# A change to a kernel

A Trainium2 kernel in Tile for eight cores. Each change is traced through the code before it is run; then its result is given, and at the end why.

## The inputs

From the reference program:

~~~python
D_MODEL = 1024
BATCH = 1
SEQ = 512
DEPTH = 1
N_MEM = 256
GRID_W = 64
EPS = 1e-6
ATT_HEADS = 8
ATT_KV_HEADS = 2
ATT_HEAD_DIM = 64
ATT_Q_DIM = ATT_HEADS * ATT_HEAD_DIM
ATT_KV_DIM = ATT_KV_HEADS * ATT_HEAD_DIM
ATT_BLOCK = 128
ROPE_THETA = 10000.0
ROPE_PAIRS_PER_AXIS = ATT_HEAD_DIM // 4
HG_HEADS = 4
HG_HEAD_K = 128
HG_HEAD_V = 128
HG_KEY_DIM = HG_HEADS * HG_HEAD_K
HG_VAL_DIM = HG_HEADS * HG_HEAD_V
HG_CHUNK = 32
MIX_WIDTH = ATT_Q_DIM + HG_VAL_DIM
IN_SPLITS = (ATT_Q_DIM, ATT_KV_DIM, ATT_KV_DIM, HG_KEY_DIM, HG_KEY_DIM, HG_KEY_DIM, HG_VAL_DIM, HG_VAL_DIM)
N_IN = ATT_Q_DIM + 2 * ATT_KV_DIM + 3 * HG_KEY_DIM + 2 * HG_VAL_DIM
X_HEADS = 4
X_HEAD_DIM = D_MODEL // X_HEADS
D_FF = 2816
CONV_W = 3
kernel_name = "hymba_axial_gqa_hgrn2_sandwich_convffn"
_drawn_inputs = setup_float32
def setup_float32(seed: int = 0) -> dict:
    key = jax.random.key(0)
    ks = jax.random.split(key, 22)
    f32 = jnp.float32
    L = DEPTH
    def nrm(k, shape, scale):
        return jax.random.normal(k, shape, f32) * scale
    def gain(k, shape):
        return 1.0 + nrm(k, shape, 0.05)
    return {
        "x": nrm(ks[0], (BATCH, SEQ, D_MODEL), 1.0),
        "mem": nrm(ks[1], (BATCH, N_MEM, D_MODEL), 1.0),
        "pre_mix_g": gain(ks[2], (L, D_MODEL)),
        "w_in": nrm(ks[3], (L, D_MODEL, N_IN), D_MODEL ** -0.5),
        "q_norm_g": gain(ks[4], (L, ATT_HEAD_DIM)),
        "k_norm_g": gain(ks[5], (L, ATT_HEAD_DIM)),
        "hg_lb": nrm(ks[6], (2, L + 1, HG_KEY_DIM), 0.5),
        "hg_out_norm_g": gain(ks[7], (L, HG_HEAD_V)),
        "w_out": nrm(ks[8], (L, MIX_WIDTH, D_MODEL), MIX_WIDTH ** -0.5),
        "post_mix_g": gain(ks[9], (L, D_MODEL)),
        "pre_x_g": gain(ks[10], (L, D_MODEL)),
        "mem_norm_g": gain(ks[11], (L, D_MODEL)),
        "w_xq": nrm(ks[12], (L, D_MODEL, D_MODEL), D_MODEL ** -0.5),
        "w_xkv": nrm(ks[13], (L, D_MODEL, 2 * D_MODEL), D_MODEL ** -0.5),
        "w_xo": nrm(ks[14], (L, D_MODEL, D_MODEL), D_MODEL ** -0.5),
        "post_x_g": gain(ks[15], (L, D_MODEL)),
        "pre_ffn_g": gain(ks[16], (L, D_MODEL)),
        "w_up": nrm(ks[17], (L, D_MODEL, 2 * D_FF), D_MODEL ** -0.5),
        "conv_w": nrm(ks[18], (L, CONV_W, 2 * D_FF), CONV_W ** -0.5),
        "conv_b": nrm(ks[19], (L, 2 * D_FF), 0.02),
        "w_down": nrm(ks[20], (L, D_FF, D_MODEL), D_FF ** -0.5),
        "post_ffn_g": gain(ks[21], (L, D_MODEL)),
    }
def setup_float32(seed=0):
    import zlib
    import numpy as np
    out = dict(_drawn_inputs(seed))
    spreads = {}
    factors = {'q_norm_g': 8.0, 'k_norm_g': 8.0, 'conv_b': 4.099, 'hg_lb': 2.879}
    for name, (base, spread) in spreads.items():
        noise = np.random.default_rng([zlib.crc32(name.encode()), seed]).standard_normal(out[name].shape)
        drawn = base * np.exp(spread * noise) if base else spread * noise
        out[name] = jnp.asarray(drawn.astype(out[name].dtype))
    for name, factor in factors.items():
        out[name] = (out[name] * factor).astype(out[name].dtype)
    return out
def setup_inputs():
    return {k: jnp.asarray(v).astype(jnp.bfloat16) for k, v in setup_float32(0).items()}
~~~

## The kernel

This version passes the check below.

~~~python
import numpy as np
import ml_dtypes
from concourse import mybir
import concourse.bass as bass
from concourse.kernels.custom_comms.mesh import tile_mesh_allgather_device, tile_mesh_alltoall_device
AF = mybir.ActivationFunctionType
ALU = mybir.AluOpType
AX = mybir.AxisListType
BF = mybir.dt.bfloat16
F32 = mybir.dt.float32
GROUPS = [list(range(8))]
EPS = 1e-6
LEVELS = (256, 128, 64, 32, 16, 8, 4, 2, 1)
def input_shard_spec():
    return {
        "mem": (None, "hbm", None),
        "w_xq": (None, None, ("core_a", "core_b")),
        "w_xo": (None, ("core_a", "core_b"), None),
        "hg_lb": (None, None, ("core_a", "core_b", "hbm")),
    }
def _constants():
    p = np.arange(128)
    ident = np.eye(128, dtype=np.float32)
    rot = np.zeros((128, 128), np.float32)
    for i in range(0, 128, 2):
        rot[i + 1, i] = -1.0
        rot[i, i + 1] = 1.0
    shift = np.zeros((128, 64), np.float32)
    shift[64 + np.arange(64), np.arange(64)] = 1.0
    bd = (p[:, None] // 64 == p[None, :] // 64).astype(np.float32) / 64.0
    pair = (p[:, None] % 64 == p[None, :] % 64).astype(np.float32)
    masks = []
    for b in (8, 4, 2, 1):
        same = p[:, None] // (2 * b) == p[None, :] // (2 * b)
        masks.append((same & (p[:, None] // b != p[None, :] // b)).astype(np.float32))
    masks.append(ident)
    cb = np.concatenate([ident, shift, bd] + masks, axis=1).astype(ml_dtypes.bfloat16)
    t = np.arange(512)
    inv = np.power(np.float32(10000.0), -np.arange(16, dtype=np.float32) / np.float32(16)).astype(np.float32)
    ang = np.concatenate([(t // 64)[:, None].astype(np.float32) * inv, (t % 64)[:, None].astype(np.float32) * inv], axis=1)
    rep = (p % 64) // 2
    cos = np.cos(ang)[:, rep].T.astype(np.float32)
    sin = np.sin(ang)[:, rep].T.astype(np.float32)
    parity = (p[:, None] // 64 == (np.arange(8)[None, :] % 2)).astype(np.float32)
    cf = np.concatenate([rot, pair, cos, sin, ident], axis=1).astype(np.float32)
    return cb, cf, parity
def kernel(tc, ins, outs):
    nc = tc.nc
    sy, ve, sc, gp, te = nc.sync, nc.vector, nc.scalar, nc.gpsimd, nc.tensor
    cb_np, cf_np, par_np = _constants()
    cb_d = nc.inline_tensor(cb_np, name="cb_const")
    cf_d = nc.inline_tensor(cf_np, name="cf_const")
    par_d = nc.inline_tensor(par_np, name="par_const")
    pid = sy.partition_id()
    pid_p = gp.partition_id()
    with tc.sbuf_pool(name="sb", bufs=1) as sb, tc.psum_pool(name="ps", bufs=1) as ps:
        sc.preload_act_table_set("natural_log_exp_and_others")
        def mm(name="mm"):
            return ps.tile([128, 512], F32, name=name, tag="mm", bufs=5)
        def trp(name="tr"):
            return ps.tile([128, 8, 128], BF, name=name, tag="tr", bufs=2)
        xx = sb.tile([128, 2, 4, 1024], BF, name="xx", tag="big16")
        xt, xs = xx[:, 0], xx[:, 1]
        xr = ins["x"][0].rearrange("(i p) d -> p i d", p=128)
        w_in = ins["w_in"][0].rearrange("(k p) n -> p k n", p=128)
        cb = sb.tile([128, cb_np.shape[1]], BF, name="cb")
        galA = sb.tile([8, 128], BF, name="galA")
        sy.dma_start(out=cb[:, 0:128], in_=cb_d[:, 0:128])
        sy.dma_start(out=xt[:, 0, :], in_=xr[:, 0, :])
        sy.dma_start(out=galA[:], in_=ins["pre_mix_g"][0].rearrange("(k p) -> k p", p=128))
        galB = sb.tile([2, 128], BF, name="galB")
        for d in range(2):
            sy.dma_start(out=galB[:, d * 64:d * 64 + 64], in_=ins["hg_lb"][d])
        for i in range(1, 4):
            sy.dma_start(out=xt[:, i, :], in_=xr[:, i, :])
        LR = sb.tile([128, 9, 2, 512], BF, name="LR", tag="LR")
        L, R = {}, {}
        for bi, b in enumerate(LEVELS):
            L[b] = LR[:, bi, 0]
            R[b] = LR[:, bi, 1]
        gall = sb.tile([128, 128], BF, name="gall")
        gp.memset(gall[:], 0.0)
        def after(op, dep, kind=mybir.DependencyClass.NoSync):
            tc.add_manual_dep(op.ins, dep.ins.name, mybir.DependencyInfo(kind, mybir.DependencyReason.DATA))
        def zero_level(bi, dep=None):
            op = gp.memset(LR[:, bi].rearrange("p a t -> p (a t)").bitcast(F32), 0.0)
            if dep is not None:
                after(op, dep)
        gp.dma_start(out=gall[33:34, 0:64], in_=ins["q_norm_g"][0:1, :])
        gp.dma_start(out=gall[33:34, 64:128], in_=ins["k_norm_g"][0:1, :])
        gp.dma_start(out=gall[32:33, :], in_=ins["hg_out_norm_g"][0:1, :])
        for i, nm in ((8, "mem_norm_g"), (16, "pre_x_g"), (36, "pre_ffn_g")):
            gall_op = gp.dma_start(out=gall[i:i + 8, :], in_=ins[nm][0].rearrange("(k p) -> k p", p=128))
        for bi in (8, 0, 1):
            zero_level(bi, gall_op)
        hw = sb.tile([128, 8192], BF, name="hw", tag="hw")
        xT = hw[:, 0:4096].rearrange("p (k t) -> p k t", k=8)
        Wa = hw[:, 4096:5632].rearrange("p (k t) -> p k t", k=8)
        Wv = hw[:, 5632:7168].rearrange("p (k t) -> p k t", k=8)
        Wc = hw[:, 7168:8192].rearrange("p (k t) -> p k t", k=8)
        sy.dma_start(out=Wa[:, :, 0:64], in_=w_in[:, :, bass.ds(pid * 64 + 1280, 64)])
        sy.dma_start(out=Wa[:, :, 64:128], in_=w_in[:, :, bass.ds(pid * 64 + 1792, 64)])
        sy.dma_start(out=Wc[:, :, 0:64], in_=w_in[:, :, bass.ds(pid * 64, 64)])
        sy.dma_start(out=Wc[:, :, 64:128], in_=w_in[:, :, bass.ds((pid // 4) * 64 + 512, 64)])
        sy.dma_start(out=Wa[:, :, 128:192], in_=w_in[:, :, bass.ds(pid * 64 + 768, 64)])
        sy.dma_start(out=Wv[:, :, 0:128], in_=w_in[:, :, bass.ds((pid // 2) * 128 + 2304, 128)])
        sy.dma_start(out=Wv[:, :, 128:192], in_=w_in[:, :, bass.ds((pid // 4) * 64 + 640, 64)])
        sy.dma_start(out=cb[:, 128:], in_=cb_d[:, 128:])
        cf = sb.tile([128, cf_np.shape[1]], F32, name="cf")
        sy.dma_start(out=cf[:], in_=cf_d[:])
        par = sb.tile([128, 1], F32, name="par")
        sy.dma_start(out=par[:], in_=par_d[:, bass.ds(pid, 1)])
        memt = sb.tile([128, 1024], BF, name="memt", tag="tb", bufs=3)
        sy.dma_start(out=memt[:], in_=ins["mem"][0])
        w_xkv = ins["w_xkv"][0].rearrange("(k p) n -> p k n", p=128)
        memw = sb.tile([128, 9216], BF, name="memw", tag="memw")
        wk = memw[:, 0:2048].rearrange("p (k n) -> p k n", k=8)
        wv = memw[:, 2048:4096].rearrange("p (k n) -> p k n", k=8)
        wq = memw[:, 4096:6144].rearrange("p (k n) -> p k n", k=8)
        wo = memw[:, 6144:8192].rearrange("p (k n) -> p k n", k=2)
        sy.dma_start(out=wq, in_=ins["w_xq"][0].rearrange("(k p) n -> p k n", p=128))
        sy.dma_start(out=wk, in_=w_xkv[:, :, bass.ds((pid // 2) * 256, 256)])
        sy.dma_start(out=wv, in_=w_xkv[:, :, bass.ds((pid // 2) * 256 + 1024, 256)])
        sy.dma_start(out=wo, in_=ins["w_xo"][0].rearrange("(k p) n -> p k n", p=128))
        whg = sb.tile([128, 8, 512], BF, name="whg", tag="whg")
        sy.dma_start(out=whg[:], in_=w_in[:, :, 2816:3328])
        wout = sb.tile([128, 8, 1024], BF, name="wout", tag="wout")
        w_out = ins["w_out"][0].rearrange("(k p) n -> p k n", p=128)
        for i in range(4):
            sy.dma_start(out=wout[:, 2 * i:2 * i + 2], in_=w_out[:, 2 * i:2 * i + 2])
        xown = sb.tile([128, 512], BF, name="xown")
        for h in range(2):
            sy.dma_start(out=xown[h * 64:h * 64 + 64, :], in_=ins["x"][0][bass.ds(pid * 64, 64), h * 512:h * 512 + 512])
        gb = sb.tile([128, 3, 512], BF, name="gb")
        for j, nm in enumerate(("post_mix_g", "post_x_g", "post_ffn_g")):
            for h in range(2):
                sy.dma_start(out=gb[h * 64:h * 64 + 64, j, :], in_=ins[nm][0:1, h * 512:h * 512 + 512].partition_broadcast(64))
        ident = cb[:, 0:128]
        bd = cb[:, 192:320]
        masks = [cb[:, 320 + 128 * i:448 + 128 * i] for i in range(5)]
        rot = cf[:, 0:128]
        pair = cf[:, 128:256]
        cos = cf[:, 256:768]
        sin = cf[:, 768:1280]
        identf = cf[:, 1280:1408]
        ones = sb.tile([128, 512], BF, name="ones")
        ve.memset(ones[:], 1.0)
        o128 = sb.tile([128, 128], BF, name="o128")
        ve.memset(o128[:], 1.0 / 128.0)
        mhalf = sb.tile([128, 8], F32, name="mhalf")
        ve.memset(mhalf[:], -0.5)
        epst = sb.tile([128, 1], F32, name="epst")
        ve.memset(epst[:], EPS)
        E1 = sb.tile([128, 512], BF, name="E1")
        ve.memset(E1[:], 1.0)
        def tf(name):
            return sb.tile([128, 512], F32, name=name, tag="tf", bufs=6)
        order = tc.manual_schedule(engines={mybir.EngineType.PE, mybir.EngineType.Activation, mybir.EngineType.DVE})
        order.__enter__()
        ss = sb.tile([128, 4], F32, name="ss")
        mv = sb.tile([128, 4], F32, name="mv")
        rs = sb.tile([128, 4], F32, name="rs")
        rsb = sb.tile([128, 3, 4], BF, name="rsb")
        zp = mm("zp")
        for _ in range(5):
            te.matmul(zp[:], lhsT=ones[:, 0:128], rhs=ones[:], start=True, stop=True, skip_group_check=True)
        gpsA = ps.tile([128, 8], BF, name="gpsA", tag="tr", bufs=2)
        te.transpose(gpsA[:], galA[:], ident[0:8, 0:8])
        gtA = sb.tile([128, 8], F32, name="gtA")
        gtB = sb.tile([128, 8], BF, name="gtB")
        ve.tensor_copy(gtA[:], gpsA[:])
        ve.tensor_copy(gtB[:], gpsA[:])
        gpsB = ps.tile([128, 2], BF, name="gpsB", tag="mm", bufs=5)
        te.transpose(gpsB[:], galB[:], ident[0:2, 0:2])
        gtL = sb.tile([128, 2], F32, name="gtL")
        ve.tensor_copy(gtL[:], gpsB[:])
        lbm = sb.tile([128, 8], F32, name="lbm")
        ve.tensor_tensor(lbm[:, 0:1], gtL[:, 0:1], gtL[:, 1:2], ALU.max)
        ve.tensor_scalar(lbm[:, 1:3], gtL[:, 0:2], lbm[:, 0:1], None, ALU.subtract)
        def sq_x(i):
            junk = sb.tile([128, 1024], BF, name="junk", tag="tb", bufs=3)
            sc.activation(junk[:], xt[:, i, :], AF.Square, accum_out=ss[:, i:i + 1])
        def ev_x(i, tp):
            ve.tensor_copy(xT[:, :, i * 128:i * 128 + 128], tp[:])
        VA = sb.tile([128, 4, 192], BF, name="VA")
        vps = []
        def v_mm(i2):
            vp = mm("vp")
            for i1 in range(2):
                i = i2 * 2 + i1
                for k in range(8):
                    te.matmul(vp[:, i1 * 192:i1 * 192 + 192], lhsT=xT[:, k, i * 128:i * 128 + 128], rhs=Wv[:, k, :], start=k == 0, stop=k == 7)
            vps.append(vp)
        def v_ev(i):
            sc.mul(VA[:, i, :], vps[i // 2][:, (i % 2) * 192:(i % 2) * 192 + 192], rs[:, i:i + 1])
        V = VA[:, :, 0:128]
        AVd = sb.tile([128, 4, 2, 64], BF, name="AVd")
        Es, dfs = {}, {}
        EBIG = (256, 128, 64, 32)
        f, w = slice(0, 64), slice(64, 128)
        def lv_df(b, eng):
            n = 256 // b
            Dv = D[:].rearrange("p (n h b) -> p n h b", h=2, b=b)
            df = tf("df")
            dv = df[:].rearrange("p (n h b) -> p n h b", h=2, b=b)
            ref = Dv[:, :, 1, 0:1].to_broadcast([128, n, b])
            eng.tensor_tensor(dv[:, :, 0, :], ref, Dv[:, :, 0, :], ALU.subtract)
            dfs[b] = df
            return eng.tensor_tensor(dv[:, :, 1, :], Dv[:, :, 1, :], ref, ALU.subtract)
        def lv_exp(b, js=None):
            if b in EBIG:
                E = EE[:, EBIG.index(b)]
            else:
                E = sb.tile([128, 512], BF, name="E", tag="E", bufs=4)
            Es[b] = E
            if b >= 128:
                for j in (range(256 // b) if js is None else js):
                    m = j * 2 * b + b
                    c = m // 128 - 1
                    sc.activation(E[:, m - b:m], D[:, m - b:m], AF.Exp, bias=D[:, m:m + 1], scale=-1.0)
                    sc.activation(E[:, m:m + b], D[:, m:m + b], AF.Exp, bias=nD[:, c:c + 1], scale=1.0)
            else:
                sc.activation(E[:], dfs[b][:], AF.Exp)
        def lv_op(b, which, eng):
            def v(t):
                return t.rearrange("p (n h b) -> p n h b", h=2, b=b)
            E = E1 if b == 1 else Es[b]
            dst, src, part, half = {"Lf": (L, K, f, 0), "Lw": (L, K, w, 1), "Rf": (R, Q, f, 1), "Rw": (R, Q, w, 0)}[which]
            eng.tensor_tensor(v(dst[b])[part, :, half, :], v(E[:])[part, :, half, :], v(src[:])[part, :, half, :], ALU.mult)
        def lv_ops(b, pool=""):
            for which in ("Lf", "Lw", "Rf", "Rw"):
                lv_op(b, which, gp if which in pool.split() else ve)
        ops_ = ps.tile([128, 512], F32, name="ops", tag="acc", bufs=1)
        ams = {}
        send1 = sb.tile([128, 8, 64], BF, name="send1")
        zrow = send1[0:1].rearrange("p r j -> p (r j)")
        ve.memset(zrow, 0.0)
        def gram(b):
            gpz = mm("gpz")
            for i in range(4):
                s0 = i * 128
                te.matmul(gpz[:, s0:s0 + 128], lhsT=(L[b] if b else K)[:, s0:s0 + 128], rhs=(R[b] if b else Q)[:, s0:s0 + 128], start=True, stop=True)
            ams[b] = gpz
        def mask(b):
            Am = sb.tile([128, 4, 128], BF, name="Am", tag="Am", bufs=3)
            bi = (8, 4, 2, 1, 0).index(b)
            ve.tensor_tensor(Am[:], ams[b][:].rearrange("p (i t) -> p i t", i=4), masks[bi].unsqueeze(1).to_broadcast([128, 4, 128]), ALU.mult)
            ams[b] = Am
        def addv(b):
            for i in range(4):
                te.matmul(ops_[:, i * 128:i * 128 + 128], lhsT=V[:, i, :], rhs=ams[b][:, i, :], start=False, stop=False, skip_group_check=True)
        def warm(dst, n):
            for _ in range(n):
                te.matmul(dst[:], lhsT=ones[:, 0:128], rhs=ones[:], start=True, stop=True, skip_group_check=True)
        def fold(out, w, n, k0=0, k1=8):
            ve.tensor_tensor(out, w, gtB[:, k0:k1].unsqueeze(2).to_broadcast([128, k1 - k0, n]), ALU.mult)
        rbp = mm("rbp")
        for i in range(4):
            tp = trp()
            for k in range(8):
                te.transpose(tp[:, k, :], xt[:, i, k * 128:k * 128 + 128], ident)
            warm(zp, 1 if i < 3 else 5)
            sq_x(i)
            ev_x(i, tp)
            if i == 1:
                sc.activation(lbm[:, 3:5], lbm[:, 1:3], AF.Exp)
        fold(Wa[:, 0:2, 0:128], Wa[:, 0:2, 0:128], 128, 0, 2)
        ve.tensor_scalar(mv[:], ss[:], 1.0 / 1024, EPS, ALU.mult, ALU.add)
        sc.activation(rs[:], mv[:], AF.Ln)
        sc.activation(rs[:], rs[:], AF.Exp, scale=-0.5)
        fold(Wa[:, 2:5, 0:128], Wa[:, 2:5, 0:128], 128, 2, 5)
        fold(Wa[:, 5:8, 0:128], Wa[:, 5:8, 0:128], 128, 5, 8)
        ve.tensor_copy(rsb[:, 0, :], rs[:])
        ve.tensor_tensor(rsb[:, 1, :], rs[:], rsb[:, 0, :], ALU.subtract)
        ve.tensor_scalar(rsb[:, 2, :], mv[:], EPS, None, ALU.mult)
        rbc = sb.tile([128, 512], F32, name="rbc")
        Wp = sb.tile([128, 8, 128], F32, name="Wp", tag="A")
        Wh = sb.tile([128, 8, 128], BF, name="Wh")
        Wl = sb.tile([128, 8, 128], BF, name="Wl")
        for hf in range(2):
            h4 = slice(hf * 4, hf * 4 + 4)
            gp.tensor_tensor(Wp[:, h4], Wc[:, h4], gtA[:, h4].unsqueeze(2).to_broadcast([128, 4, 128]), ALU.mult)
        fold(Wh[:], Wc, 128)
        for hf in range(2):
            h4 = slice(hf * 4, hf * 4 + 4)
            wl_op = gp.tensor_tensor(Wl[:, h4], Wp[:, h4], Wh[:, h4], ALU.subtract)
        for bi in (5, 6, 7):
            zero_level(bi, wl_op)
        gps = ps.tile([128, 128], BF, name="gps", tag="tr", bufs=2)
        for k in range(8):
            te.matmul(zp[:], lhsT=Wa[:, k, 0:128], rhs=xT[:, k, :], start=k == 0, stop=k == 7)
            if k == 5:
                for i in range(4):
                    for a in range(2):
                        te.matmul(rbp[:, i * 128:i * 128 + 128], lhsT=rsb[:, a, i:i + 1].to_broadcast([128, 128]), rhs=ident, start=a == 0, stop=a == 1)
        sc.copy(rbc[:], rbp[:])
        cp = mm("cp")
        for k in range(8):
            te.matmul(cp[:], lhsT=Wh[:, k, :], rhs=xT[:, k, :], start=k == 0, stop=False)
        te.transpose(gps[:], gall[:], ident)
        zr = tf("zr")
        ve.tensor_tensor(zr[:], zp[:], rbc[:], ALU.mult)
        ve.tensor_scalar(zr[:], zr[:], -40.0, None, ALU.max)
        ve.tensor_tensor(lbm[:, 5:6], lbm[:, 3:4], lbm[:, 4:5], ALU.add)
        ve.reciprocal(lbm[:, 5:6], lbm[:, 5:6])
        lb = sb.tile([128, 3], F32, name="lb")
        ve.tensor_tensor(lb[:, 0:1], lbm[:, 3:4], lbm[:, 5:6], ALU.mult)
        ve.tensor_tensor(lb[:, 1:2], lbm[:, 4:5], lbm[:, 5:6], ALU.mult)
        ve.tensor_scalar(lb[:, 0:1], lb[:, 0:1], 1e-18, None, ALU.max)
        ve.tensor_scalar(lb[:, 2:3], lb[:, 1:2], -1.0, None, ALU.mult)
        sc.activation(zr[:], zr[:], AF.Exp, scale=-1.0)
        sc.activation(zr[:], zr[:], AF.Ln, bias=1.0)
        gt = sb.tile([128, 44], F32, name="gt")
        Wq2 = sb.tile([128, 8, 128], BF, name="Wq2", tag="sG")
        ve.tensor_tensor(Wq2[:].rearrange("p k (a n) -> p k a n", a=2), Wa[:, :, 128:192].unsqueeze(2).to_broadcast([128, 8, 2, 64]),
                         gtB[:].unsqueeze(2).unsqueeze(3).to_broadcast([128, 8, 2, 64]), ALU.mult)
        ve.tensor_copy(gt[:], gps[:, 0:44])
        for k in range(8):
            te.matmul(cp[:], lhsT=Wl[:, k, :], rhs=xT[:, k, :], start=False, stop=k == 7)
        qp = mm("qp")
        def qp_mm(k0, k1):
            for k in range(k0, k1):
                te.matmul(qp[:], lhsT=Wq2[:, k, :], rhs=xT[:, k, :], start=k == 0, stop=k == 7)
        qp_mm(0, 4)
        sg = tf("sg")
        sc.activation(sg[:], zr[:], AF.Exp, scale=-1.0)
        X = tf("X")
        ve.memset(X[64:128, 0:1], 0.0)
        sc.activation(X[0:64, :], sg[0:64, :], AF.Ln, bias=lb[0:64, 0:1], scale=lb[0:64, 1:2])
        sc.activation(X[64:128, 1:512], sg[64:128, 0:511], AF.Ln, bias=lb[64:128, 0:1], scale=lb[64:128, 1:2])
        K = sb.tile([128, 512], BF, name="K")
        Q = sb.tile([128, 512], BF, name="Q")
        ve.tensor_scalar(K[:], sg[:], lb[:, 2:3], lb[:, 1:2], ALU.mult, ALU.add)
        fold(Wv[:, 0:4], Wv[:, 0:4], 192, 0, 4)
        csq = sb.tile([128, 512], BF, name="csq", tag="jk", bufs=2)
        sc.activation(csq[:], cp[:], AF.Square)
        wv_op = gp.tensor_tensor(Wv[:, 4:8], Wv[:, 4:8], gtB[:, 4:8].unsqueeze(2).to_broadcast([128, 4, 192]), ALU.mult)
        after(wv_op, wl_op)
        cps = tf("cps")
        sc.mul(cps[:], cp[:], gt[:, 33:34])
        msp = mm("msp")
        te.matmul(msp[:], lhsT=bd, rhs=csq[:], start=True, stop=False, skip_group_check=True)
        for i in range(4):
            te.matmul(msp[:, i * 128:i * 128 + 128], lhsT=rsb[:, 2, i:i + 1].to_broadcast([128, 128]), rhs=ident, start=False, stop=True, skip_group_check=True)
        rp = mm("rp")
        te.matmul(rp[:], lhsT=rot, rhs=cps[:], start=True, stop=True)
        qp_mm(4, 8)
        y1 = tf("y1")
        y1_op = gp.tensor_tensor(y1[:], cps[:], cos, ALU.mult)
        D = sb.tile([128, 512], F32, name="D")
        ve.tensor_tensor_scan(D[:], ones[:], X[:], 0.0, ALU.mult, ALU.add)
        nD = sb.tile([128, 3], F32, name="nD")
        ve.tensor_scalar(nD[:], D[:].rearrange("p (a b) -> p a b", b=128)[:, 1:4, 0], -1.0, None, ALU.mult)
        lv_df(8, gp)
        df4_op = lv_df(4, gp)
        EE = sb.tile([128, 4, 512], BF, name="EE", tag="A")
        sc.activation(E1[:].rearrange("p (n h) -> p n h", h=2)[:, :, 0], X[:].rearrange("p (n h) -> p n h", h=2)[:, :, 1], AF.Exp)
        rst = tf("rst")
        sc.activation(rst[:], msp[:], AF.Ln)
        sc.activation(rst[:], rst[:], AF.Exp, scale=-0.5)
        lv_exp(256)
        lv_exp(128, (0,))
        vps = {}
        def v_mm(i):
            if i % 2 == 0:
                vps[i // 2] = mm("vp")
            vp, o = vps[i // 2], (i % 2) * 192
            for k in range(8):
                te.matmul(vp[:, o:o + 192], lhsT=xT[:, k, i * 128:i * 128 + 128], rhs=Wv[:, k, :], start=k == 0, stop=k == 7)
        v_mm(0)
        y2 = tf("y2")
        ve.tensor_tensor(y2[:], rp[:], sin, ALU.mult)
        ve.tensor_tensor(y2[:], y2[:], y1[:], ALU.add)
        lv_op(1, "Lf", ve)
        lv_op(1, "Lw", ve)
        lv_exp(128, (1,))
        y = sb.tile([128, 512], BF, name="y")
        ve.tensor_tensor(y[:], y2[:], rst[:], ALU.mult)
        lv_exp(8)
        kp = mm("kp")
        te.matmul(kp[:], lhsT=cb[:, 128:256], rhs=y[:], start=True, stop=True)
        v_mm(1)
        kT = sb.tile([65, 512], BF, name="kT")
        gp.memset(kT[64:65, :], 1.0)
        sc.copy(kT[0:64, :], kp[0:64, :])
        qr = tf("qr")
        ve.tensor_tensor(qr[:], qp[:], rbc[:], ALU.mult)
        sq = tf("sq")
        ve.tensor_scalar(sq[:], qr[:], -40.0, None, ALU.max)
        lv_exp(4)
        v_ev(0)
        v_ev(1)
        sc.activation(sq[:], sq[:], AF.Exp, scale=-1.0)
        sc.activation(sq[:], sq[:], AF.Ln, bias=1.0)
        sc.activation(sq[:], sq[:], AF.Exp, scale=-1.0)
        lv_df(2, gp)
        hTo = sb.tile([128, 8, 64], BF, name="hTo")
        ho_op = gp.tensor_tensor(hTo[:], xT[:, :, bass.ds(pid_p * 64, 64)], gtA[:].unsqueeze(2).to_broadcast([128, 8, 64]), ALU.mult)
        after(ho_op, df4_op)
        for bi in (2, 3, 4):
            zero_level(bi, ho_op)
        rbo = sb.tile([128, 64], F32, name="rbo")
        rbo_op = gp.tensor_copy(rbo[:], rbc[:, bass.ds(pid_p * 64, 64)])
        after(rbo_op, df4_op)
        for b in (256, 128):
            lv_op(b, "Lf", ve)
            lv_op(b, "Lw", ve)
        mx = sb.tile([128, 4], F32, name="mx")
        spps = []
        for i in range(4):
            spp = mm("spp")
            te.matmul(spp[:], lhsT=y[0:64, i * 128:i * 128 + 128], rhs=kT[0:64, :], start=True, stop=True)
            spps.append(spp)
        v_mm(2)
        v_mm(3)
        wup = sb.tile([128, 8, 2, 352], BF, name="wup", tag="hw")
        w_up = ins["w_up"][0].rearrange("(k p) n -> p k n", p=128)
        for g in range(2):
            sy.dma_start(out=wup[:, :, g, :], in_=w_up[:, :, bass.ds(pid * 352 + g * 2816, 352)])
        cw = sb.tile([4, 2, 352], BF, name="cw")
        for g in range(2):
            sy.dma_start(out=cw[0:3, g, :], in_=ins["conv_w"][0][:, bass.ds(pid * 352 + g * 2816, 352)])
            sy.dma_start(out=cw[3:4, g, :], in_=ins["conv_b"][:, bass.ds(pid * 352 + g * 2816, 352)])
        for i in range(4):
            ve.reduce_max(mx[:, i:i + 1], spps[i][:], axis=AX.X)
        mxb = sb.tile([128, 4], BF, name="mxb")
        ve.tensor_scalar(mxb[:], mx[:], -1.0, None, ALU.mult)
        wqT = xx[:, 1, 2:4].rearrange("p a (k n) -> p a k n", k=8)
        def wq_tr(dc):
            tp = trp()
            for k in range(8):
                te.transpose(tp[:, k, :], wq[:, k, dc * 128:dc * 128 + 128], ident)
            return tp
        lv_df(64, gp)
        lv_df(32, gp)
        lv_df(16, gp)
        v_ev(2)
        v_ev(3)
        lv_exp(2)
        wqp = wq_tr(0)
        mtp = mm("mtp")
        for i in range(4):
            te.matmul(mtp[:, i * 128:i * 128 + 128], lhsT=mxb[:, i:i + 1].to_broadcast([128, 128]), rhs=ident, start=True, stop=True)
        ve.tensor_tensor(Q[:], qr[:], sq[:], ALU.mult)
        ve.tensor_copy(y[64:65, :], mtp[64:65, :])
        tpm = trp()
        for k in range(8):
            te.transpose(tpm[:, k, :], memt[:, k * 128:k * 128 + 128], ident)
        mT = sb.tile([128, 8, 128], BF, name="mT", tag="tb", bufs=3)
        for d in range(2):
            gp.tensor_copy(AVd[:, :, d, :], VA[:, :, 128:192])
        PT = xx[:, 1, 0:2].rearrange("p a (b t) -> p (a b) t", b=2)
        gram(0)
        sc.copy(wqT[:, 0], wqp[:])
        def st(i):
            stp = mm("stp")
            te.matmul(stp[:], lhsT=kT[:, i * 128:i * 128 + 128], rhs=y[0:65, :], start=True, stop=True)
            sc.activation(PT[:, i, :], stp[:], AF.Exp, scale=0.125)
        def gram_ev(b):
            g_ = sb.tile([128, 4, 128], BF, name="gev", tag="gev", bufs=2)
            sc.copy(g_[:], ams[b][:].rearrange("p (i t) -> p i t", i=4))
            Am = sb.tile([128, 4, 128], BF, name="Am", tag="Am", bufs=3)
            bi = (8, 4, 2, 1, 0).index(b)
            gp.tensor_tensor(Am[:], g_[:], masks[bi].unsqueeze(1).to_broadcast([128, 4, 128]), ALU.mult)
            ams[b] = Am
        def wmem(name, w):
            t = mm(name)
            for dc in range(2):
                for k in range(8):
                    te.matmul(t[:, dc * 128:dc * 128 + 128], lhsT=w[:, k, dc * 128:dc * 128 + 128], rhs=mT[:, k, :], start=k == 0, stop=k == 7)
            return t
        KT = sb.tile([128, 2, 128], BF, name="KT")
        VT = sb.tile([128, 2, 128], BF, name="VT")
        lv_op(1, "Rf", ve)
        lv_op(1, "Rw", ve)
        lv_ops(8, pool="Rw")
        gram_ev(0)
        st(0)
        st(1)
        gram(1)
        lv_exp(64)
        gram_ev(1)
        st(2)
        st(3)
        ve.tensor_tensor(mT[:], tpm[:], gt[:, 8:16].unsqueeze(2).to_broadcast([128, 8, 128]), ALU.mult)
        te.matmul(ops_[:], lhsT=ones[0:1, 0:128], rhs=zrow, start=True, stop=False, skip_group_check=True)
        gram(8)
        lv_ops(4, pool="Rw")
        wqp = wq_tr(1)
        kps = wmem("kps", wk)
        sc.copy(KT[:], kps[:, 0:256].rearrange("p (a n) -> p a n", a=2))
        lv_ops(2, pool="Rw")
        gram(4)
        vps_ = wmem("vps_", wv)
        lv_exp(32)
        lv_exp(16)
        lv_ops(64, pool="Rw")
        mask(8)
        gram(2)
        addv(0)
        den = mm("den")
        for i in range(4):
            te.matmul(den[:], lhsT=ones[:, 0:128], rhs=PT[:, i, :], start=i == 0, stop=i == 3)
        sc.copy(VT[:], vps_[:, 0:256].rearrange("p (a n) -> p a n", a=2))
        mss = sb.tile([128, 4], F32, name="mss")
        rsmb = sb.tile([128, 2], BF, name="rsmb")
        junk = sb.tile([128, 1024], BF, name="junk", tag="tb", bufs=3)
        sc.activation(junk[:], memt[:], AF.Square, accum_out=mss[:, 0:1])
        addv(8)
        oa = mm("oa")
        for i in range(4):
            te.matmul(oa[:], lhsT=AVd[:, i], rhs=PT[:, i, :], start=i == 0, stop=i == 3)
        rden = tf("rden")
        sc.activation(rden[:], den[:], AF.Ln)
        sc.activation(rden[:], rden[:], AF.Exp, scale=-1.0)
        for b in (128, 256):
            lv_op(b, "Rf", ve)
            lv_op(b, "Rw", ve)
        lv_ops(32, pool="Rw")
        mask(4)
        lv_ops(16, pool="Rw")
        mask(2)
        addv(1)
        sc.activation(mss[:, 1:2], mss[:, 0:1], AF.Ln, bias=epst[:], scale=1.0 / 1024)
        sc.activation(mss[:, 2:3], mss[:, 1:2], AF.Exp, scale=-0.5)
        sc.copy(wqT[:, 1], wqp[:])
        sendA = sb.tile([128, 8, 64], BF, name="sendA")
        ve.scalar_tensor_tensor(sendA[:], oa[:].rearrange("p (r j) -> p r j", r=8), par[:], rden[:].rearrange("p (r j) -> p r j", r=8), ALU.mult, ALU.mult)
        recvA = sb.tile([128, 8, 64], BF, name="recvA")
        tile_mesh_alltoall_device(tc, recvA[:], sendA[:], replica_groups=GROUPS, stream="a0")
        rmb = sb.tile([128, 128], F32, name="rmb")
        gz = sb.tile([128, 256], F32, name="gz")
        sG = sb.tile([128, 2, 4, 128], BF, name="sG", tag="sG")
        GA = sb.tile([128, 2, 8, 4, 128], BF, name="GA")
        HA = sb.tile([128, 2, 8, 512], BF, name="HA", tag="big16")
        A = sb.tile([128, 4, 512], BF, name="A", tag="A")
        apA = [mm("apA"), mm("apA")]
        apB = []
        def ap_at(i):
            return apA[i // 2], i * 128, (i % 2) * 256 + (i % 2) * 128
        for i in range(4):
            ap_, s0, d0 = ap_at(i)
            te.matmul(ap_[:, d0:d0 + 128], lhsT=L[64][:, s0:s0 + 128], rhs=R[64][:, s0:s0 + 128], start=i % 2 == 0, stop=False, skip_group_check=True)
        for i in range(4):
            t1 = (i ^ 1) * 128
            o1 = (i % 2) * 256 + ((i ^ 1) % 2) * 128
            te.matmul(apA[i // 2][:, o1:o1 + 128], lhsT=L[128][:, i * 128:i * 128 + 128], rhs=R[128][:, t1:t1 + 128], start=False, stop=True, skip_group_check=True)
        for i in range(4):
            ap_, s0, d0 = ap_at(i)
            for j in range(2):
                c, o = s0 + j * 64, d0 + j * 64
                te.matmul(ap_[j * 64:j * 64 + 64, o:o + 64], lhsT=L[32][:, c:c + 64], rhs=R[32][:, c:c + 64], start=False, stop=False, skip_group_check=True)
        for i in range(4):
            ap_, s0, d0 = ap_at(i)
            for j in range(4):
                c, o = s0 + j * 32, d0 + j * 32
                te.matmul(ap_[j * 32:j * 32 + 32, o:o + 32], lhsT=L[16][:, c:c + 32], rhs=R[16][:, c:c + 32], start=False, stop=True, skip_group_check=True)
        A2 = A[:].rearrange("p a t -> p (a t)")
        sc.copy(A2[:, 0:512], apA[0][:])
        ve.tensor_copy(A2[:, 512:1024], apA[1][:])
        for a in range(2):
            ap_ = mm("apB")
            t0 = 256 if a == 0 else 0
            for i1 in range(2):
                s0 = (a * 2 + i1) * 128
                te.matmul(ap_[:, i1 * 256:i1 * 256 + 256], lhsT=L[256][:, s0:s0 + 128], rhs=R[256][:, t0:t0 + 256], start=True, stop=True)
            apB.append(ap_)
        sc.copy(A2[:, 1024:1536], apB[0][:])
        ve.tensor_copy(A2[:, 1536:2048], apB[1][:])
        addv(4)
        addv(2)
        for i in range(4):
            t0 = 256 * (i // 2)
            te.matmul(ops_[:, t0:t0 + 256], lhsT=V[:, i, :], rhs=A2[:, i * 256:i * 256 + 256], start=False, stop=False, skip_group_check=True)
        for i in range(4):
            t0 = 256 * (1 - i // 2)
            te.matmul(ops_[:, t0:t0 + 256], lhsT=V[:, i, :], rhs=A2[:, 1024 + i * 256:1280 + i * 256], start=False, stop=True, skip_group_check=True)
        ve.tensor_copy(rsmb[:, 0:1], mss[:, 2:3])
        ve.tensor_tensor(rsmb[:, 1:2], mss[:, 2:3], rsmb[:, 0:1], ALU.subtract)
        sc.copy(send1[:], ops_[:].rearrange("p (r j) -> p r j", r=8))
        recv1 = sb.tile([128, 8, 64], BF, name="recv1")
        tile_mesh_alltoall_device(tc, recv1[:], send1[:], replica_groups=GROUPS, stream="a1")
        rmp = ps.tile([128, 128], F32, name="rmp", tag="mm", bufs=5)
        for a in range(2):
            te.matmul(rmp[:], lhsT=rsmb[:, a:a + 1].to_broadcast([128, 128]), rhs=ident, start=a == 0, stop=a == 1)
        ve.tensor_copy(rmb[:], rmp[:])
        gtp = mm("gtp")
        for h in range(4):
            for k in range(8):
                te.matmul(gtp[:, h * 64:h * 64 + 64], lhsT=whg[:, k, h * 128:h * 128 + 128], rhs=hTo[:, k, :], start=k == 0, stop=k == 7)
        gpss = []
        for j2 in range(2):
            gps_ = mm("gps_")
            for k4 in range(4):
                k = (k4 // 2) * 4 + j2 * 2 + k4 % 2
                for dc in range(2):
                    te.matmul(gps_[:, k4 * 128:k4 * 128 + 128], lhsT=wqT[:, dc, k, :], rhs=KT[:, dc, :], start=dc == 0, stop=dc == 1)
            gpss.append(gps_)
        attT = sb.tile([128, 4, 64], BF, name="attT")
        rva = recvA[:].rearrange("p (h two) j -> p h two j", two=2)
        ve.tensor_tensor(attT[:], rva[:, :, 0, :], rva[:, :, 1, :], ALU.add)
        gg = sb.tile([128, 256], F32, name="gg")
        ve.tensor_tensor(gz[:].rearrange("p (h j) -> p h j", h=4), gtp[:, 0:256].rearrange("p (h j) -> p h j", h=4), rbo[:].unsqueeze(1).to_broadcast([128, 4, 64]), ALU.mult)
        ve.tensor_scalar(gg[:], gz[:], -40.0, None, ALU.max)
        sc.activation(gg[:], gg[:], AF.Exp, scale=-1.0)
        def sg_send(j2):
            ve.tensor_tensor(sG[:, j2], gpss[j2][:].rearrange("p (k n) -> p k n", k=4), rmb[:].unsqueeze(1).to_broadcast([128, 4, 128]), ALU.mult)
            tile_mesh_allgather_device(tc, GA[:, j2].rearrange("p r k n -> p r (k n)"), sG[:, j2].rearrange("p k n -> p (k n)"), "R p f -> S p R f", replica_groups=GROUPS, stream=f"g{j2}")
        def rowmm(dst, chunks, start=True, stop=True):
            n = len(chunks)
            for c in range(2):
                for j, (lt, rh) in enumerate(chunks):
                    for h in range(2):
                        te.matmul(dst[c][h * 64:h * 64 + 64, 0:256], lhsT=lt, rhs=rh(h, c), start=start and j == 0, stop=stop and j == n - 1)
        def wo_(j):
            return lambda h, c: wout[:, j, h * 512 + c * 256:h * 512 + c * 256 + 256]
        mp = (mm("mp"), mm("mp"))
        rowmm(mp, [(attT[:, j, :], wo_(j)) for j in range(2)], stop=False)
        rv = recv1[:].rearrange("p (h two) j -> p h two j", two=2)
        osum = sb.tile([128, 4, 64], F32, name="osum")
        ve.tensor_tensor(osum[:], rv[:, :, 0, :], rv[:, :, 1, :], ALU.add)
        sg_send(0)
        osq = sb.tile([128, 256], BF, name="osq")
        osf = osum[:].rearrange("p h j -> p (h j)")
        sc.activation(osq[:], osf, AF.Square)
        sc.activation(gg[:], gg[:], AF.Ln, bias=1.0)
        sc.activation(gg[:], gg[:], AF.Exp, scale=-1.0)
        omp = mm("omp")
        te.matmul(omp[:, 0:256], lhsT=o128[:], rhs=osq[:], start=True, stop=True)
        rowmm(mp, [(attT[:, j, :], wo_(j)) for j in range(2, 4)], start=False, stop=False)
        gate = sb.tile([128, 256], F32, name="gate")
        ve.scalar_tensor_tensor(gate[:], gz[:], gt[:, 32:33], gg[:], ALU.mult, ALU.mult)
        og = sb.tile([128, 256], F32, name="og")
        ve.tensor_tensor(og[:], osf, gate[:], ALU.mult)
        org = sb.tile([128, 256], F32, name="org")
        sc.activation(org[:], omp[:, 0:256], AF.Ln, bias=epst[:])
        sc.activation(org[:], org[:], AF.Exp, scale=-0.5)
        hps = []
        for hf in range(2):
            hps_ = mm("hps_")
            for dc in range(2):
                te.matmul(hps_[:], lhsT=VT[:, dc, :], rhs=wo[:, dc, hf * 512:hf * 512 + 512], start=dc == 0, stop=dc == 1)
            hps.append(hps_)
        recT = sb.tile([128, 4, 64], BF, name="recT")
        ve.tensor_tensor(recT[:].rearrange("p h j -> p (h j)"), og[:], org[:], ALU.mult)
        sg_send(1)
        sH = sb.tile([128, 2, 512], BF, name="sH")
        for c in range(2):
            sc.mul(sH[:, c, 0:256], hps[0][:, c * 256:c * 256 + 256], mss[:, 2:3])
            ve.tensor_scalar(sH[:, c, 256:512], hps[1][:, c * 256:c * 256 + 256], mss[:, 2:3], None, ALU.mult)
            tile_mesh_allgather_device(tc, HA[:, c], sH[:, c], "R p f -> S p R f", replica_groups=GROUPS, stream=f"h{c}")
        sp = (mm("sp"), mm("sp"))
        rowmm(mp, [(recT[:, j, :], wo_(4 + j)) for j in range(4)], start=False)
        lo, hi = slice(0, 256), slice(256, 512)
        def stat_gain(src, st, out, g):
            jk = sb.tile([128, 512], BF, name="jk", tag="jk", bufs=2)
            for c, sl_ in enumerate((lo, hi)):
                sc.activation(jk[:, sl_], src[c][:, 0:256], AF.Square, accum_out=st[:, c:c + 1])
            for c, sl_ in enumerate((lo, hi)):
                ve.tensor_tensor(out[:, sl_], src[c][:, 0:256], g[:, sl_], ALU.mult)
        def pairsum(s, cols, between=None):
            pp = mm("pp")
            for c in range(cols):
                if c and between is not None:
                    warm(*between)
                te.matmul(pp[:, 0:1], lhsT=pair, rhs=s[:, c:c + 1], start=c == 0, stop=c == cols - 1)
            return pp
        def rstd(dst, src):
            sc.activation(dst, src, AF.Ln, bias=epst[:], scale=1.0 / 1024)
            sc.activation(dst, dst, AF.Exp, scale=-0.5)
        st_ = sb.tile([128, 24], F32, name="st_")
        lo, hi = slice(0, 256), slice(256, 512)
        mpg = tf("mpg")
        stat_gain(mp, st_[:, 0:2], mpg, gb[:, 0, :])
        pp1 = pairsum(st_[:, 0:2], 2, (sp[0], 1))
        rstd(st_[:, 2:3], pp1[:, 0:1])
        x1 = sb.tile([128, 512], F32, name="x1")
        for c in (lo, hi):
            ve.scalar_tensor_tensor(x1[:, c], mpg[:, c], st_[:, 2:3], xown[:, c], ALU.mult, ALU.add)
        warm(sp[0], 3)
        w_dn = ins["w_down"][0]
        wdn = []
        late = sb.tile([128, 8192], BF, name="late", tag="wout")
        wd_parts = [sb.tile([128, n, 3, 1024], BF, name=f"wd{gi}", tag=tag) for gi, (tag, n) in enumerate((("memw", 3), ("LR", 3), ("whg", 1)))]
        wds = [p_[:, i] for p_, n in zip(wd_parts, (3, 3, 1)) for i in range(n)] + [late[:, 4096:7168].rearrange("p (a n) -> p a n", a=3)]
        def load_wd(q, after):
            wd = wds[q]
            s = q
            for dma in (sy.dma_start(out=wd[:, 0:2, :], in_=w_dn[s * 352:s * 352 + 256, :].rearrange("(j p) n -> p j n", p=128)),
                        sy.dma_start(out=wd[0:96, 2, :], in_=w_dn[s * 352 + 256:s * 352 + 352, :])):
                tc.add_manual_dep(dma.ins, after.ins.name, mybir.DependencyInfo(mybir.DependencyClass.Sync, mybir.DependencyReason.DATA))
            wdn.append(wd)
        x1T = sb.tile([128, 4, 128], BF, name="x1T")
        tps = [ps.tile([128, 2, 128], F32, name="tr", tag="tr", bufs=2) for _ in range(2)]
        gx = gt[:, 16:24].rearrange("p (h j) -> p j h", h=2)
        for j2 in range(2):
            for j in (2 * j2, 2 * j2 + 1):
                te.transpose(tps[j2][:, j % 2, :], x1[:, j * 128:j * 128 + 128], identf)
            if j2 == 0:
                warm(sp[0], 1)
            js = slice(2 * j2, 2 * j2 + 2)
            ve.tensor_tensor(x1T[:, js].rearrange("p j (h r) -> p j h r", h=2), tps[j2][:].rearrange("p j (h r) -> p j h r", h=2),
                             gx[:, js].unsqueeze(3).to_broadcast([128, 2, 2, 64]), ALU.mult)
        jk = sb.tile([128, 512], BF, name="jk", tag="jk", bufs=2)
        sc.activation(jk[:], x1[:], AF.Square, accum_out=st_[:, 3:4])
        order_k = [(hf, j) for j2 in range(2) for hf in range(2) for j in (2 * j2, 2 * j2 + 1)]
        def sp_mm(ks, start, stop):
            for n, (hf, j) in enumerate(ks):
                for h in range(2):
                    for c in range(2):
                        te.matmul(sp[c][h * 64:h * 64 + 64, 0:256], lhsT=x1T[:, j, hf * 64:hf * 64 + 64], rhs=GA[:, j // 2, h * 4 + c * 2:h * 4 + c * 2 + 2, hf * 2 + j % 2, :],
                                  start=start and n == 0, stop=stop and n == len(ks) - 1)
        sp_mm(order_k[0:4], True, False)
        pp2 = pairsum(st_[:, 3:4], 1)
        rstd(st_[:, 4:5], pp2[:, 0:1])
        ve.tensor_scalar(st_[:, 5:6], pp2[:, 0:1], 1.0 / 1024, EPS, ALU.mult, ALU.add)
        sm = sb.tile([128, 8], F32, name="sm")
        ve.tensor_scalar(sm[:, 7:8], st_[:, 4:5], 1.0 / 16, None, ALU.mult)
        sp_mm(order_k[4:8], False, True)
        yp = (mm("yp"), mm("yp"))
        warm(yp[0], 7)
        P = sb.tile([128, 2, 256], BF, name="P")
        rsm = sb.tile([128, 2], F32, name="rsm")
        Pn = sb.tile([128, 512], BF, name="Pn", tag="ph")
        for h in range(2):
            mx_op = ve.reduce_max(sm[:, h:h + 1], sp[h][:, 0:256], axis=AX.X)
            if h == 0:
                for q in range(3):
                    load_wd(q, mx_op)
            ve.tensor_scalar(sm[:, 2 + h:3 + h], sm[:, h:h + 1], sm[:, 7:8], -1.0, ALU.mult, ALU.mult)
        PnT = sb.tile([128, 4, 128], BF, name="PnT")
        tps = [trp(), trp()]
        for h in range(2):
            sc.activation(P[:, h, :], sp[h][:, 0:256], AF.Exp, bias=sm[:, 2 + h:3 + h], scale=sm[:, 7:8], accum_out=sm[:, 4 + h:5 + h])
            ve.reciprocal(rsm[:, h:h + 1], sm[:, 4 + h:5 + h])
            ve.tensor_scalar(Pn[:, h * 256:h * 256 + 256], P[:, h, :], rsm[:, h:h + 1], None, ALU.mult)
        for h in range(2):
            for j in (2 * h, 2 * h + 1):
                te.transpose(tps[h][:, j, :], Pn[:, j * 128:j * 128 + 128], ident)
            ve.tensor_copy(PnT[:, 2 * h:2 * h + 2], tps[h][:, 2 * h:2 * h + 2, :])
        rowmm(yp, [(PnT[:, q, hh * 64:hh * 64 + 64], (lambda r: lambda h, c: HA[:, c, r, h * 256:h * 256 + 256])((hh * 2 + q // 2) * 2 + q % 2))
                   for q2 in range(2) for hh in range(2) for q in (2 * q2, 2 * q2 + 1)])
        up0 = mm("up")
        ypg = tf("ypg")
        jk = sb.tile([128, 512], BF, name="jk", tag="jk", bufs=2)
        jk2 = sb.tile([128, 512], BF, name="jk", tag="jk", bufs=2)
        for c, sl_ in enumerate((lo, hi)):
            sc.activation(jk[:, sl_], yp[c][:, 0:256], AF.Square, accum_out=st_[:, 20 + c:21 + c])
            ve.tensor_tensor(ypg[:, sl_], yp[c][:, 0:256], gb[:, 1, sl_], ALU.mult)
            ve.scalar_tensor_tensor(jk2[:, sl_], x1[:, sl_], 2.0, ypg[:, sl_], ALU.mult, ALU.mult, accum_out=st_[:, 8 + c:9 + c])
            ve.scalar_tensor_tensor(jk2[:, sl_], ypg[:, sl_], 1.0, ypg[:, sl_], ALU.mult, ALU.mult, accum_out=st_[:, 14 + c:15 + c])
        pp3 = pairsum(st_[:, 20:22], 2, (up0, 1))
        rstd(st_[:, 7:8], pp3[:, 0:1])
        ve.tensor_tensor(st_[:, 10:11], st_[:, 8:9], st_[:, 9:10], ALU.add)
        ve.tensor_tensor(st_[:, 12:13], st_[:, 14:15], st_[:, 15:16], ALU.add)
        ve.tensor_scalar(st_[:, 10:11], st_[:, 12:13], st_[:, 7:8], st_[:, 10:11], ALU.mult, ALU.add)
        ve.tensor_scalar(st_[:, 11:12], st_[:, 7:8], 1.0 / 1024, None, ALU.mult)
        x2 = sb.tile([128, 512], F32, name="x2")
        for c in (lo, hi):
            ve.scalar_tensor_tensor(x2[:, c], ypg[:, c], st_[:, 7:8], x1[:, c], ALU.mult, ALU.add)
        warm(up0, 3)
        pp4 = mm("pp")
        te.matmul(pp4[:, 0:1], lhsT=pair, rhs=st_[:, 10:11], start=True, stop=True)
        sc.activation(st_[:, 13:14], pp4[:, 0:1], AF.Ln, bias=st_[:, 5:6], scale=st_[:, 11:12])
        sc.activation(st_[:, 13:14], st_[:, 13:14], AF.Exp, scale=-0.5)
        sc.preload_act_table_set("silu_and_others")
        h3 = sb.tile([128, 512], BF, name="h3", tag="ph")
        h3T = sb.tile([128, 4, 128], BF, name="h3T")
        h3A = late[:, 0:4096].rearrange("p (j r n) -> p j r n", j=4, r=8)
        gf = gt[:, 36:44].rearrange("p (h j) -> p j h", h=2)
        tps = [trp(), trp()]
        warm(up0, 4)
        for c in (lo, hi):
            ve.tensor_scalar(h3[:, c], x2[:, c], st_[:, 13:14], None, ALU.mult)
        for j in range(4):
            te.transpose(tps[j // 2][:, j, :], h3[:, j * 128:j * 128 + 128], ident)
        for j in range(4):
            h3_op = ve.tensor_tensor(h3T[:, j].rearrange("p (h r) -> p h r", h=2), tps[j // 2][:, j].rearrange("p (h r) -> p h r", h=2),
                             gf[:, j].unsqueeze(2).to_broadcast([128, 2, 64]), ALU.mult)
            tile_mesh_allgather_device(tc, h3A[:, j], h3T[:, j], "R p f -> S p R f", replica_groups=GROUPS, stream=f"h3{j}")
        cwp = ps.tile([128, 6, 4], BF, name="cwp", tag="tr", bufs=2)
        for g in range(2):
            for j in range(3):
                w_ = 128 if j < 2 else 96
                te.transpose(cwp[0:w_, g * 3 + j, :], cw[:, g, j * 128:j * 128 + w_], ident[0:4, 0:4])
        cwt = sb.tile([128, 6, 4], F32, name="cwt")
        for g in range(2):
            ve.tensor_copy(cwt[:, g * 3:g * 3 + 2, :], cwp[:, g * 3:g * 3 + 2, :])
            ve.tensor_copy(cwt[0:96, g * 3 + 2, :], cwp[0:96, g * 3 + 2, :])
        warm(up0, 8)
        h3v = [h3A[:, j].rearrange("p r (h t) -> p h r t", h=2) for j in range(4)]
        dp = (ps.tile([128, 512], F32, name="dp", tag="acc", bufs=1), ps.tile([128, 512], F32, name="dp1", tag="tr", bufs=2))
        def up_mm(up, j, g, q):
            w_ = 128 if j < 2 else 96
            for h in range(2):
                op = te.matmul(up[0:w_, :], lhsT=wup[:, h * 4 + q, g, j * 128:j * 128 + w_], rhs=h3v[q][:, h], start=q == 0 and h == 0, stop=q == 3 and h == 1)
            return op
        recvs = []
        acts = [sb.tile([128, 8, 64], BF, name=f"act{j}") for j in range(3)]
        ve.memset(acts[2][96:128], 0.0)
        for j in range(3):
            w_ = 128 if j < 2 else 96
            ups = [up0 if j == 0 else mm("up"), mm("up")]
            if j == 0:
                for q in range(4):
                    for g in range(2):
                        up_mm(ups[g], j, g, q)
                for q in range(3, 8):
                    load_wd(q, h3_op)
            else:
                for g in range(2):
                    for q in range(4):
                        up_mm(ups[g], j, g, q)
            cv = [tf("cv0"), tf("cv1")]
            def taps(g, t0, t1, first):
                up, a_, c_ = ups[g], cv[g], cwt[0:w_, g * 3 + j, :]
                l0, r1 = max(t0, 1), min(t1, 511)
                if first:
                    sc.activation(a_[0:w_, t0:t1], up[0:w_, t0:t1], AF.Identity, bias=c_[:, 3:4], scale=c_[:, 1:2])
                else:
                    ve.scalar_tensor_tensor(a_[0:w_, l0:t1], up[0:w_, l0 - 1:t1 - 1], c_[:, 0:1], a_[0:w_, l0:t1], ALU.mult, ALU.add)
                    ve.scalar_tensor_tensor(a_[0:w_, t0:r1], up[0:w_, t0 + 1:r1 + 1], c_[:, 2:3], a_[0:w_, t0:r1], ALU.mult, ALU.add)
            sl = tf("sl")
            taps(0, 0, 512, True)
            taps(0, 0, 512, False)
            taps(1, 0, 512, True)
            sc.activation(sl[0:w_, :], cv[0][0:w_, :], AF.Silu)
            taps(1, 0, 512, False)
            if j == 2:
                sc.preload_act_table_set("natural_log_exp_and_others")
            act = acts[j]
            (ve if j == 2 else gp).tensor_tensor(act[0:w_].rearrange("p r j -> p (r j)"), sl[0:w_, :], cv[1][0:w_, :], ALU.mult)
            ra = late[:, 7168 + j * 512:7680 + j * 512] if j < 2 else sb.tile([128, 512], BF, name="ra2", tag="ph")[:]
            ra = ra.rearrange("p (r n) -> p r n", r=8)
            tile_mesh_alltoall_device(tc, ra, act[:], replica_groups=GROUPS, stream=f"ffn{j}")
            recvs.append((ra, w_))
        for j in range(3):
            ra, w_ = recvs[j]
            for c in range(2):
                for s in range(8):
                    for h in range(2):
                        te.matmul(dp[c][h * 64:h * 64 + 64, 0:256], lhsT=ra[0:w_, s, :], rhs=wdn[s][0:w_, j, h * 512 + c * 256:h * 512 + c * 256 + 256],
                                  start=j == 0 and s == 0, stop=j == 2 and s == 7)
        x3 = tf("x3")
        stat_gain(dp, st_[:, 16:18], x3, gb[:, 2, :])
        pp5 = pairsum(st_[:, 16:18], 2)
        rstd(st_[:, 18:19], pp5[:, 0:1])
        xo = sb.tile([128, 512], BF, name="xo")
        allx = sb.tile([128, 2, 8, 256], BF, name="allx", tag="big16")
        for i, c in enumerate((lo, hi)):
            ve.scalar_tensor_tensor(xo[:, c], x3[:, c], st_[:, 18:19], x2[:, c], ALU.mult, ALU.add)
            tile_mesh_allgather_device(tc, allx[:, i], xo[:, c], "R p f -> S p R f", replica_groups=GROUPS, stream=f"o{i}")
        order.__exit__(None, None, None)
        ov = outs[0][0].rearrange("(s r) n -> r s n", s=8)
        for i in range(2):
            for h in range(2):
                (sc if h else sy).dma_start(out=ov[:, :, h * 512 + i * 256:h * 512 + i * 256 + 256], in_=allx[h * 64:h * 64 + 64, i])
~~~

## The check

Each version is built for the chip and then run in the instruction-level simulator with its race detector on. The run must end, and the outputs must be finite and agree with the reference within bounds. A version can fail by a data race, a semaphore race, a deadlock, NaN or inf, wrong values, a read of memory that it has not written, or a refusal by the build. The simulator fills memory that was never written with NaN and refuses most reads of bytes that still belong to an earlier tile. Tile gives a tile its slot at its first write; tiles of one tag take their slots in the order in which the code first writes them, while other ready work may be reordered; a deadlock over slots is found when the kernel is built.

## Change 1, to the kernel above

~~~diff
--- before.py
+++ after.py
@@ -1,5 +1,6 @@
 import numpy as np
 import ml_dtypes
+from concourse.libnrt import PhysicalAddress, get_dma_mask_from_physical, logical_to_physical_core_id
 from concourse import mybir
 import concourse.bass as bass
 from concourse.kernels.custom_comms.mesh import tile_mesh_allgather_device, tile_mesh_alltoall_device
@@ -849,8 +850,19 @@
         allx = sb.tile([128, 2, 8, 256], BF, name="allx", tag="big16")
         for i, c in enumerate((lo, hi)):
             ve.scalar_tensor_tensor(xo[:, c], x3[:, c], st_[:, 18:19], x2[:, c], ALU.mult, ALU.add)
-            tile_mesh_allgather_device(tc, allx[:, i], xo[:, c], "R p f -> S p R f", replica_groups=GROUPS, stream=f"o{i}")
         order.__exit__(None, None, None)
+        with tc.collective(replica_groups=GROUPS, shared_outs=[allx[:]], sems=2) as cc:
+            for arm in tc.SwitchCoreId([mybir.EngineType.Pool]):
+                rank = arm.logical % 8
+                chip = arm.logical - rank
+                phys = [logical_to_physical_core_id(chip + r, arm.node_id_4) for r in range(8)]
+                masks = [get_dma_mask_from_physical(p, phys[0]) for p in phys]
+                pa = PhysicalAddress.from_phys(phys[0], node_id=arm.node_id_4)
+                for i, c in enumerate((lo, hi)):
+                    cc.remote_dma(allx[:, i, rank], xo[:, c], remote_sem=cc.sems[i], pid=pa.pnc, routing_id=pa.rid, dma_engine_mask=masks[rank])
+                if rank == 0:
+                    for i in range(2):
+                        cc.wait_inc(cc.sems[i], sum(bin(m).count("1") for m in masks), acquire=[allx[:, i]])
         ov = outs[0][0].rearrange("(s r) n -> r s n", s=8)
         for i in range(2):
             for h in range(2):
~~~

### Trace

1. The diff, in order.
 - Hunk 1 imports `PhysicalAddress`, `get_dma_mask_from_physical` and `logical_to_physical_core_id`.
 - Hunk 2 deletes the two `tile_mesh_allgather_device` calls, streams `o0` and `o1`, which filled `allx[:, i]` from `xo[:, c]`.
 - It adds one `tc.collective` over `GROUPS` with `shared_outs=[allx[:]]` and two semaphores. Inside is a per-core switch on Pool, two `remote_dma` calls per core, and two `wait_inc` calls under `if rank == 0`.
 - The four output DMAs from `allx` stay as they were. No PSUM bank, pool tag or tile shape changes; `allx` is still [128, 2, 8, 256] bf16 under `big16`.

2. Shapes of the new operands. `allx[:, i, rank]` is [128, 256] bf16. `xo[:, c]`, with `c` equal to `lo` or `hi`, is also [128, 256] bf16. Both lie in SBUF with the partitions in dim 0, and the dtypes match, so there is no cast. The issuing engine is Pool, which may issue plain DMAs. Rank 0 writes `allx[:, 0, 0]` and `allx[:, 1, 0]`, rank 3 writes `[:, 0, 3]` and `[:, 1, 3]`, and rank 7 writes `[:, 0, 7]` and `[:, 1, 7]`. No two senders name one byte. The sixteen slices cover 2 × 8 × 256 elements per partition, the whole tile, provided they all land on one core.

3. Slots. `allx` needs 2 × 8 × 256 × 2 = 8192 bytes per partition. The slot is sized by `xx` and `HA`: `xx` holds 2 × 4 × 1024 × 2 = 16384 bytes and `HA` 2 × 8 × 512 × 2 = 16384. No space grows. The tag's order of first writes is still `xx`, `HA`, `allx`, so the slot changes no order that could deadlock.

4. Does a remote write land on rank 0 while that core still reads `HA`? The readers of `HA` are the `yp` matmuls. Each core's `xo` depends on the later h3 allgather and FFN all-to-alls, which need data from every rank. Rank 0's h3 depends on its `ypg`, which depends on its own `yp` matmuls. So an arriving o-slice lies behind rank 0's last `HA` read through data. `shared_outs=[allx[:]]` also declares the tile as the destination; the readiness handshake behind it is not printed. The data chain closes this place for rank 0.

5. Source and local order. `xo[:, lo]` and `xo[:, hi]` are written by `ve.scalar_tensor_tensor` before either DMA, and Tile tracks that pair. `xo` is a single tile and nothing writes it again, so no later write can overtake the DMA's read. `order.__exit__` now comes before the collective. The manual schedule covered PE, Activation and DVE, while the new instructions are on Pool, so the move removes no order that they need.

6. Semaphore arithmetic on rank 0. `masks[r]` is the engine mask for the route from core r to `phys[0]`, and sender r passes `masks[rank]`. Each half i uses its own `cc.sems[i]`, and the wait amount is the sum of the bit counts of the eight masks. If each engine in a mask contributes one increment, every sender adds its own bit count once to each semaphore. The total meets the wait only when all eight have landed. The Trainium skill says that a DMA's semaphore counts the engines that finish independently, and that only the full count means the data has landed. Waiting for the whole sum fits that. The exact increment of `remote_dma` is not printed. The two halves do not share a semaphore, so half 1 cannot fill half 0's count.

7. Which core receives? `phys[0]` is the physical id of logical core `chip + 0`. `pa = PhysicalAddress.from_phys(phys[0], ...)` is the same on all eight arms, and both DMAs pass `pid=pa.pnc, routing_id=pa.rid`. By hand:
 - rank 0: destination core 0, `allx[:, 0:2, 0]`;
 - rank 1: destination core 0, `allx[:, 0:2, 1]`;
 - rank 7: destination core 0, `allx[:, 0:2, 7]`.

 No arm names core 1 to 7 as a destination. The deleted allgather had `"R p f -> S p R f"`, which delivered all eight slices to every core. The change is therefore a gather to rank 0, not an allgather.

8. What do ranks 1 to 7 do next? The output lines lie outside the switch: `(sc if h else sy).dma_start(out=ov[...], in_=allx[h * 64:h * 64 + 64, i])`. They carry no condition on the rank, so core 1 also issues four DMAs that together read all 8192 bytes per partition of its own `allx`. Who wrote those bytes on core 1? The only writers named are the remote DMAs, and all sixteen go to core 0. Even core 1's own slice of `xo` goes to core 0 rather than into its local `allx`.

9. Is there another writer on core 1 under the name `allx`? The only other mentions are the allocation, the `shared_outs` argument and the `acquire` argument, which sits under `if rank == 0`. Declaring a tile as an output moves no data. The slot on core 1 last held `HA`, written by the h0 and h1 allgathers, and `xx` before that. So the bytes read are those of an earlier tile, which the check refuses. If that read were allowed, cores 1 to 7 would store H data as the answer.

10. Could ranks 1 to 7 go unobserved? Each core executes its program, and the output DMAs are real reads in it. Even if only rank 0's output were compared, the read itself remains on the other seven cores. How the simulator marks a tile declared in `shared_outs` on a core that receives nothing is not printed; it is the one opening for a pass.

11. Weighing. Shapes, slot order, source order and the rank 0 count show no fault. The unconditional read of `allx` on ranks 1 to 7, with no writer there, is met on every schedule and comes before any comparison of values. The forecast is a refused read of memory that still holds another tile's data; wrong values on seven cores rank second.

Verdict before the run: it reads memory that it has not written, or goes out of bounds (chance of passing: 27 in 100).

### Result

The version read memory that it had not written, or went out of bounds.

~~~text
concourse.bass_interp.WorkerFailure: Worker process crashed during simulation: 2 (exit code 1), 3 (exit code 1), 4 (exit code 1), 5 (exit code 1), 6 (exit code 1), 7 (exit code 1), 8 (exit code 1)
Worker 2 raised RuntimeError: Attempt to read data for sbuf tensor allx_1413 (id: 151) accessed memory that's potentially conflicting with
- HA_710 (line 536, id: 101)
(The other workers' errors are in this exception's `raised`, and on stderr.)
~~~

## Why change 1 failed

Another version passed the same check. Against the failing version:

~~~diff
--- before.py
+++ after.py
@@ -796,6 +796,8 @@
             for h in range(2):
                 op = te.matmul(up[0:w_, :], lhsT=wup[:, h * 4 + q, g, j * 128:j * 128 + w_], rhs=h3v[q][:, h], start=q == 0 and h == 0, stop=q == 3 and h == 1)
             return op
+        allx = sb.tile([128, 2, 8, 256], BF, name="allx", tag="big16")
+        after(gp.memset(allx[:], 0.0), h3_op)
         recvs = []
         acts = [sb.tile([128, 8, 64], BF, name=f"act{j}") for j in range(3)]
         ve.memset(acts[2][96:128], 0.0)
@@ -847,7 +849,6 @@
         pp5 = pairsum(st_[:, 16:18], 2)
         rstd(st_[:, 18:19], pp5[:, 0:1])
         xo = sb.tile([128, 512], BF, name="xo")
-        allx = sb.tile([128, 2, 8, 256], BF, name="allx", tag="big16")
         for i, c in enumerate((lo, hi)):
             ve.scalar_tensor_tensor(xo[:, c], x3[:, c], st_[:, 18:19], x2[:, c], ALU.mult, ALU.add)
         order.__exit__(None, None, None)
~~~

Every arm builds its destination from `phys[0]`, so all sixteen slices go to rank 0's `allx`. The deleted `tile_mesh_allgather_device` calls had filled every core's copy. The four output DMAs, outside the switch, still read the whole `allx` on every core. On the other seven cores no instruction writes it, so the bytes of tag `big16` still belong to the previous tile, `HA`. The message agrees: workers 2 to 8 failed, and worker 2's read of `allx_1413` conflicts with `HA_710`. Worker 1 is not listed; it is likely rank 0, the only receiver.

The repair moves the allocation ahead of the FFN and adds `after(gp.memset(allx[:], 0.0), h3_op)`. That local write makes the bytes `allx`'s on every core, so on the other seven the read finds zeros. Only rank 0 gathers the answer; the others store zeros, and the pass shows that the check accepts this. The memset gives defined bytes but restores no allgather on the seven cores.

On a chip nothing would refuse the read: those cores would store stale `HA` bytes, finite but wrong (not run). Since the passing version's seven cores store zeros there, only the checker objects. The deciding rule is the stated check: most reads of bytes that still belong to an earlier tile are refused, and the output DMAs' read of `allx` is one of them.

The trace in hindsight. The forecast was right. Steps 7 to 9 decided it: one destination, an unconditional read, no local writer. Step 10 left open how a tile in `shared_outs` counts on a core that receives nothing; the result settles that: the declaration alone does not make the bytes count as `allx`'s there. The increment assumed in step 6 was not printed, and step 4 left the readiness handshake unprinted; the failure does not test either. Step 11 ranked "wrong values on seven cores" second; the passing version stores zeros on those seven and still passes, so that was no fault under this check. 8192 and 16384 bytes and sixteen slices recount.

To carry over. When an allgather is replaced by a gather to one core, check every unconditional later read of the destination on the other cores, and find which local instruction writes that tile there before the read.
